# A change to a kernel

A Trainium2 kernel in raw Bass. Each change is traced through the code before it is run; then its result is given, and at the end why.

## The inputs

From the reference program:

~~~python
D_MODEL = 1024
BATCH = 1
SEQ = 2048
DEPTH = 1
CHUNK = 64
ROPE_THETA = 10000.0
A_HEADS = 8
A_KV_HEADS = 2
A_HEAD_DIM = 64
A_WINDOW = 128
A_WINDOW_CHUNKS = A_WINDOW // CHUNK
B_HEADS = 4
B_HEAD_DIM = 64
B_V_DIM = 2 * B_HEAD_DIM
Q_BLOCK = 128
N_GROUPS = 4
EXPERTS_PER_GROUP = 8
N_EXPERTS = N_GROUPS * EXPERTS_PER_GROUP
TOP_K = 2
EXPERT_FF = 512
ALPHA = (2.0 * DEPTH) ** 0.25
BETA = (8.0 * DEPTH) ** -0.25
LN_EPS = 1e-5
RMS_EPS = 1e-5
NEG_INF = -1e30
A_Q_W = A_HEADS * A_HEAD_DIM
A_KV_W = A_KV_HEADS * A_HEAD_DIM
B_QK_W = B_HEADS * 2 * B_HEAD_DIM
B_V_W = B_HEADS * B_V_DIM
GATE_W = 2 * D_MODEL
IN_SIZES = [A_Q_W, A_KV_W, A_KV_W, B_QK_W, B_QK_W, B_V_W, GATE_W]
IN_W = sum(IN_SIZES)
IN_SPLITS = [int(v) for v in np.cumsum(IN_SIZES[:-1])]
kernel_name = 'hybrid_swa_sink_diffattn_hmoe_deepnorm'
_drawn_inputs = setup_inputs
def setup_inputs(seed: int = 0) -> dict:
    key = jax.random.key(seed)
    ks = jax.random.split(key, 24)
    L, D = DEPTH, D_MODEL
    f32 = jnp.float32
    nrm = lambda k, shape, std: (jax.random.normal(k, shape, f32) * std)
    x = jax.random.normal(ks[0], (BATCH, SEQ, D), f32)
    offs = jax.random.randint(ks[1], (BATCH, 1), 0, 1024, dtype=jnp.int32)
    positions = (jnp.arange(SEQ, dtype=jnp.int32)[None, :] + offs).astype(jnp.int32)
    return {
        'x': x,
        'positions': positions,
        'w_in': nrm(ks[2], (L, D, IN_W), D ** -0.5),
        'b_gate': nrm(ks[3], (L, GATE_W), 0.02),
        'sinks': nrm(ks[4], (L, A_HEADS), 0.5),
        'lambda_q1': nrm(ks[5], (L, B_HEAD_DIM), 0.1),
        'lambda_k1': nrm(ks[6], (L, B_HEAD_DIM), 0.1),
        'lambda_q2': nrm(ks[7], (L, B_HEAD_DIM), 0.1),
        'lambda_k2': nrm(ks[8], (L, B_HEAD_DIM), 0.1),
        'subln_g': 1.0 + nrm(ks[9], (L, B_V_DIM), 0.02),
        'w_proj_a': nrm(ks[10], (L, A_Q_W, D), BETA * A_Q_W ** -0.5),
        'w_proj_b': nrm(ks[11], (L, B_V_W, D), BETA * B_V_W ** -0.5),
        'w_out': nrm(ks[12], (L, D, D), BETA * D ** -0.5),
        'ln1_g': 1.0 + nrm(ks[13], (L, D), 0.02),
        'ln1_b': nrm(ks[14], (L, D), 0.02),
        'w_group': nrm(ks[15], (L, D, N_GROUPS), D ** -0.5),
        'b_group': nrm(ks[16], (L, N_GROUPS), 0.01),
        'w_router': nrm(ks[17], (L, D, N_EXPERTS), D ** -0.5),
        'b_router': nrm(ks[18], (L, N_EXPERTS), 0.01),
        'w_gate_up': nrm(ks[19], (L, N_EXPERTS, D, 2 * EXPERT_FF), D ** -0.5),
        'w_down': nrm(ks[20], (L, N_EXPERTS, EXPERT_FF, D), BETA * EXPERT_FF ** -0.5),
        'ln2_g': 1.0 + nrm(ks[21], (L, D), 0.02),
        'ln2_b': nrm(ks[22], (L, D), 0.02),
    }
def setup_inputs(seed=0):
    import zlib
    import numpy as np
    out = dict(_drawn_inputs(seed))
    spreads = {}
    factors = {'b_gate': 8.0,
     'sinks': 200.0,
     'lambda_q1': 176.275,
     'lambda_k1': 3.495,
     'lambda_q2': 4.37,
     'lambda_k2': 5.533,
     'subln_g': 20.618,
     'b_group': 22.554,
     'b_router': 15.597,
     'ln2_g': 20.683,
     'ln2_b': 21.381,
     'w_proj_a': 4.61}
    for name, (base, spread) in spreads.items():
        noise = np.random.default_rng([zlib.crc32(name.encode()), seed]).standard_normal(out[name].shape)
        drawn = base * np.exp(spread * noise) if base else spread * noise
        out[name] = __import__('jax').numpy.asarray(drawn.astype(out[name].dtype))
    for name, factor in factors.items():
        out[name] = (out[name] * factor).astype(out[name].dtype)
    return out
~~~

## The kernel

This version passes the check below. Parts that the changes do not touch are left out, as marked.

~~~python
import math
from contextlib import ExitStack
import numpy as np
import concourse.bass as bass
from concourse import mybir
from concourse.alu_op_type import AluOpType as ALU
F32 = mybir.dt.float32
F32R = mybir.dt.float32r
I32 = mybir.dt.int32
ACT = mybir.ActivationFunctionType
AX = mybir.AxisListType
P = 128
SEQ = 2048
D = 1024
KD = D // P
NT = SEQ // P
# ... lines 17 to 21 left out
B_HEADS = 4
BV = 128
# ... lines 24 to 27 left out
ALPHA = 2.0 ** 0.25
EPS = 1e-5
# ... lines 30 to 36 left out
QKV = A_Q + 2 * A_K + 2 * B_QK + B_V
GATE = 2 * D
BANK = 512
# ... lines 40 to 42 left out
VW = A_K + B_V
MAXT = (2 * SEQ) // P + NE - 1
class Phase:
# ... lines 46 to 51 left out
        done = self.ctx.__exit__(*a)
# ... lines 53 to 56 left out
    def sb(self, name, shape, dt=F32):
        return self.ctx.enter_context(self.nc.sbuf_tensor(f"{self.name}_{name}", shape, dt))
    def ps(self, name, shape, dt=F32):
        return self.ctx.enter_context(self.nc.psum_tensor(f"{self.name}_{name}", shape, dt))
    def sem(self, name):
        self.used.append(self.nc.alloc_semaphore(f"{self.name}_{name}"))
        return self.used[-1]
    def sems(self, name, n):
        return [self.sem(f"{name}{i}") for i in range(n)]
    def block(self):
        return self.ctx.enter_context(self.nc.Block())
def settled(eng, passed):
    eng.sem_inc(passed, 1)
def f(ap):
    return ap.bitcast(F32)
# ... lines 72 to 74 left out
        block = ph.block()
        @block.gpsimd
        def _(pool):
            nc.gpsimd.memset(ident[:], 0.0).then_inc(zeroed, 1)
            pool.wait_ge(zeroed, 1)
            nc.gpsimd.affine_select(out=ident[:], in_=ident[:], compare_op=ALU.not_equal, fill=1.0, base=0,
                                    pattern=[[-1, P]], channel_multiplier=1).then_inc(made, 1)
            pool.wait_ge(made, 1)
def prepare_phase(nc, w_in, positions, inv_freq, w_hi, w_lo, cos_t, sin_t, nsin_t):
    NB = 4
# ... lines 85 to 91 left out
        raw = ph.sb("raw", [P, NB, QKV])
        pos_i = ph.sb("pos_i", [P, NT], I32)
        pos_f = ph.sb("pos_f", [P, NT])
        inv = ph.sb("inv", [P, HALF])
# ... lines 96 to 99 left out
        w_loaded, w_his, w_los = ph.sems("w_loaded", NB), ph.sem("w_his"), ph.sems("w_los", NB)
        tables_in, table_step, angles, tables = ph.sem("tables_in"), ph.sem("table_step"), ph.sems("angles", 2), ph.sem("tables")
        tmp = ph.sb("tmp", [P, NT, HALF])
        block = ph.block()
# ... lines 104 to 107 left out
        def _(pool):
            for k in POOL_LOW:
                low(pool, nc.gpsimd, k)
        @block.sync
        def _(sp):
            with nc.allow_non_contiguous_dma("one position a partition"):
                sp.dma_start(pos_i[:], positions.rearrange("b (t p) -> p (b t)", p=P)).then_inc(tables_in, 16)
            sp.dma_start(inv[:], inv_freq.to_broadcast([P, HALF])).then_inc(tables_in, 16)
            for k in range(KD):
                if k >= NB:
                    sp.wait_ge(w_los[k % NB], k // NB)
                sp.dma_start(raw[:, k % NB, :], w_in[0, k * P:(k + 1) * P, 0:QKV]).then_inc(w_loaded[k % NB], 16)
        @block.scalar
        def _(act):
            for k in range(KD):
                act.wait_ge(w_loaded[k % NB], 16 * (k // NB + 1))
                nc.scalar.activation(w_hi[:, k, 0:QKV], raw[:, k % NB, :], ACT.Copy).then_inc(w_his, 1)
            for n, (table, reduced) in enumerate(((sin_t, red), (cos_t, turns))):
                act.wait_ge(angles[n], 1)
                nc.scalar.activation(table[:], reduced[:], ACT.Sin).then_inc(tables, 1)
            act.wait_ge(tables, 2)
            nc.scalar.activation(nsin_t[:], sin_t[:], ACT.Copy, scale=-1.0).then_inc(tables, 1)
            act.wait_ge(tables, 3)
# ... lines 131 to 164 left out
def project_phase(nc, x, w_hi, w_lo, cos_t, sin_t, nsin_t, ident, xt_hi, xt_lo, qk_hi, qk_lo, v_hi, v_lo):
    HX = D // 2
    with Phase(nc, "j") as ph:
        x_in = ph.sb("x_in", [P, 2, D])
        xh = ph.sb("xh", [P, 2, D], F32R)
        xl = ph.sb("xl", [P, 2, D], F32R)
        by_cos = ph.sb("by_cos", [P, 2, BANK])
        by_sin = ph.sb("by_sin", [P, 2, BANK])
        turned = ph.sb("turned", [P, 2, BANK])
# ... lines 174 to 177 left out
        pg = [ph.ps(f"pg{j}", [P, BANK]) for j in range(5)]
        pt = [ph.ps(f"pt{j}", [P, BANK]) for j in range(2)]
        px = ph.ps("px", [P, HX])
        x_loaded = ph.sems("x_loaded", 2)
        x_turned, x_hi, x_lo, x_stored = ph.sem("x_turned"), ph.sem("x_hi"), ph.sem("x_lo"), ph.sems("x_stored", 2)
        product = ph.sems("product", 5)
        v_hi_done, v_lo_done = ph.sem("v_hi_done"), ph.sem("v_lo_done")
        scaled, rotated = ph.sem("scaled"), ph.sem("rotated")
        transposed, qk_hi_done, qk_lo_done = ph.sem("transposed"), ph.sem("qk_hi_done"), ph.sem("qk_lo_done")
        stored = ph.sem("stored")
        block = ph.block()
        ROT = [j for j, g in enumerate(GROUPS) if g[1]]
        VOFF = {1: 0, 4: A_K}
        @block.sync
        def _(sp):
            def load(t, u):
                sp.dma_start(x_in[:, u, :], x[0, bass.ts(t, P), :]).then_inc(x_loaded[u], 16)
# ... lines 195 to 269 left out
        def _(pool):
            pool.sem_inc(rotated, 2)
            with pool.Fori(0, NT) as t:
                for r in range(4):
                    n, w = 4 * t + r, GROUPS[ROT[r]][1]
                    pool.wait_ge(scaled, n + 5)
                    pool.wait_ge(transposed, n + 1)
                    nc.gpsimd.tensor_tensor(turned[:, r % 2, 0:w], by_cos[:, r % 2, 0:w], by_sin[:, r % 2, 0:w],
                                            ALU.add).then_inc(rotated, 1)
# ... lines 279 to 320 left out
        def _(dve):
# ... lines 322 to 374 left out
                low(3)
# ... lines 376 to 474 stand in the diff
    GH = A_HEADS // A_KV
    assert A_KV == 2
    UNITS = A_KV * NT
    with Phase(nc, "a") as ph:
# ... lines 479 to 488 left out
        parts = ph.sb("parts", [P, A_KV, GH, 2, HD])
        o = ph.sb("o", [P, 2, A_KV, GH, HD])
        sink = ph.sb("sink", [P, A_KV, GH])
        mx, m, nb, se, den, inv, sums, diff = (ph.sb(n, [P, A_KV, GH]) for n in
                                               ("mx", "m", "nb", "se", "den", "inv", "sums", "diff"))
        raw = ph.sb("raw", [P, 2, D])
        mask_f = ph.sb("mask_f", [P, P + 2 * W])
        mask = ph.sb("mask", [P, P + 2 * W], F32R)
        bank = [ph.ps(f"s{g}", [P, GH // 2, BANK]) for g in range(A_KV)]
        tp = ph.ps("tp", [CHUNK, GH, P])
        tc = ph.ps("tc", [P, GH, P])
        po = [ph.ps(f"o{g}", [P, GH, 2, HD]) for g in range(A_KV)]
# ... lines 501 to 503 left out
        turned, t_hi, t_lo, pv, scaled = (ph.sem(n) for n in ("turned", "t_hi", "t_lo", "pv", "scaled"))
        added, stored = ph.sem("added"), ph.sems("stored", 2)
        w_in, w_his, w_los = ph.sems("w_in", 2), ph.sem("w_his"), ph.sem("w_los")
        block = ph.block()
# ... lines 508 to 569 left out
            def low_w(n):
                pool.wait_ge(w_his, n + 1)
                nc.gpsimd.tensor_tensor(w_lo[:, n, :], raw[:, n % 2, :], f(w_hi[:, n, :]), ALU.subtract).then_inc(w_los, 1)
# ... lines 573 to 661 left out
        def _(dve):
# ... lines 663 to 683 left out
            def unit(n, k, u, g, n0, tail):
# ... lines 685 to 694 left out
                if not n0:
                    dve.wait_ge(summed, 2 * n)
                    if g:
                        scale(n - 1, k, u, 0)
                    else:
                        scale(n - 1, k - (1 - u), 1 - u, 1)
            maxima(0, 0)
            maxima(1, 1)
# ... lines 703 to 709 stand in the diff
    AHEAD = 3
    groups = [(i * P + P + BANK - 1) // BANK for i in range(NQ)]
    before = [sum(groups[:i]) for i in range(NQ + 1)]
    GB = before[NQ]
    SB = MAPS * GB
    def keys(i, g):
        return slice(g * BANK, min((g + 1) * BANK, (i + 1) * P))
    steps = [(i, g) for i in range(NQ) for g in range(groups[i])]
    first_step = before[:NQ]
    scores_at, exps_at, combine_at = [[] for _ in steps], [[] for _ in steps], [[] for _ in steps]
    for n, (i, g) in enumerate(steps):
        if i + AHEAD < NQ:
            scores_at[n] += [(i + AHEAD, g)] + ([(i + AHEAD, g + 1)] if g + 1 == groups[i] < groups[i + AHEAD] else [])
        if i:
            combine_at[max(n - 2, first_step[i - 1])].append((i, g))
# ... lines 725 to 739 stand in the diff
        mall = ph.sb("mall", [P, AHEAD + 1, MAPS])
        nb = ph.sb("nb", [P, AHEAD + 1, MAPS])
        sums = ph.sb("sums", [P, AHEAD + 1, MAPS])
        inv = ph.sb("inv", [P, AHEAD + 1, MAPS])
        coef = ph.sb("coef", [P, AHEAD + 1])
# ... lines 745 to 749 left out
        mask_f = ph.sb("mask_f", [P, 2, P])
# ... lines 751 to 757 stand in the diff
        pv, scaled, added, stored = ph.sem("pv"), ph.sem("scaled"), ph.sem("added"), ph.sems("stored", 2)
        lam_loaded, lam_step, lam_ready, mask_step = ph.sem("lam_loaded"), ph.sem("lam_step"), ph.sem("lam_ready"), ph.sem("mask_step")
        maxed, inverted, coefed = ph.sem("maxed"), ph.sem("inverted"), ph.sem("coefed")
        block = ph.block()
        @block.sync
        def _(sp):
            for n, lam in enumerate(lambdas):
                sp.dma_start(lam_in[:, n, :], lam.to_broadcast([P, HD])).then_inc(lam_loaded, 16)
            with sp.Fori(0, B_HEADS) as h:
                sp.wait_ge(scores, SB * h + 1)
                for c in range(NCH):
                    cols = slice(c * BANK, (c + 1) * BANK)
                    def part(src, piece):
                        return src[bass.ds(h + piece, 1), :, cols].rearrange("a (m p) n -> p (a m) n", m=MAPS)
                    for half, q_src in ((0, qk_hi), (1, qk_lo)):
                        at_ = slice(half * HD, (half + 1) * HD)
# ... lines 774 to 785 stand in the diff
            pool.wait_ge(mask_step, 1)
            nc.gpsimd.memset(mask_f[0:1, 0, 0:CHUNK], 1.0).then_inc(mask_step, 1)
            nc.gpsimd.memset(mask_f[0:1, 1, CHUNK:P], NEG).then_inc(mask_step, 1)
            with pool.Fori(0, B_HEADS) as h:
                for i in range(NQ):
                    pool.wait_ge(scaled, NQ * h + i + 3)
                    if i >= 2:
                        pool.wait_ge(stored[i % 2], 16 * (NQ // 2 * h + i // 2))
                    nc.gpsimd.tensor_tensor(o[:, i % 2, :], parts[:, i % 2, 0, :], parts[:, i % 2, 1, :], ALU.add).then_inc(added, 1)
                    pool.wait_ge(added, NQ * h + i + 1)
                    pool.dma_start(ob[i * P:(i + 1) * P, bass.ds(h * BV, BV)], o[:, i % 2, :]).then_inc(stored[i % 2], 16)
                for u in range(2):
                    pool.wait_ge(stored[u], 16 * (NQ // 2) * (h + 1))
        @block.tensor
# ... lines 800 to 805 stand in the diff
                diag = ks.stop == (i + 1) * P
# ... lines 807 to 818 left out
            def turn(h, i, g):
                n = before[i] + g
                pe.wait_ge(combined, GB * h + n + 1)
# ... lines 822 to 843 stand in the diff
                for i in range(AHEAD):
                    for g in range(groups[i]):
                        scores_of(h, i, g)
                turn(h, 0, 0)
# ... lines 848 to 855 stand in the diff
            act.wait_ge(lam_step, 2)
            nc.scalar.activation(lam_exp[:], lam_sum[:], ACT.Exp).then_inc(lam_ready, 1)
            def exps(h, i, m):
                u, L = i % (AHEAD + 1), (i + 1) * P
                act.wait_ge(biased, NQ * h + i + 1)
                nc.scalar.activation(sc[:, u, m, 0:L], sc[:, u, m, 0:L], ACT.Exp, bias=nb[:, u, m:m + 1],
                                     scale=SCALE, accum_out=sums[:, u, m:m + 1]).then_inc(exped, 1)
# ... lines 863 to 893 stand in the diff
            nc.vector.tensor_tensor(lam_prod[:], lam_in[:, 0:4:2, :], lam_in[:, 1:4:2, :], ALU.mult).then_inc(lam_step, 1)
# ... lines 895 to 897 left out
            nc.vector.tensor_tensor(neg_lam[:], lam_exp[:, 1:2], lam_exp[:, 0:1], ALU.subtract).then_inc(lam_step, 1)
# ... lines 899 to 917 left out
            def invert(h, i):
# ... lines 919 to 922 left out
                nc.vector.reciprocal(inv[:, u, :], sums[:, u, :]).then_inc(inverted, 1)
            def weigh(h, i):
                u, k = i % (AHEAD + 1), NQ * h + i
                dve.wait_ge(inverted, k + 1)
                nc.vector.scalar_tensor_tensor(coef[:, u:u + 1], inv[:, u, 1:2], neg_lam[:], sums[:, u, 0:1],
# ... lines 928 to 942 stand in the diff
                        copies(h, i, g)
                    maximum(h, i)
                    bias(h, i)
                invert(h, 0)
                weigh(h, 0)
                combine(h, 0, 0)
# ... lines 949 to 955 stand in the diff
                        invert(h, j)
                    for j in copied_blocks:
                        bias(h, j)
# ... lines 959 to 962 left out
# ... lines 963 to 968 stand in the diff
        gt = ph.sb("gt", [P, 2, GATE])
        xin = ph.sb("xin", [P, 2, D])
# ... lines 971 to 973 left out
        pa = ph.sb("pa", [P, D])
        pb = ph.sb("pb", [P, D])
        y = ph.sb("y", [P, 2, D])
# ... lines 977 to 983 stand in the diff
        sd, rs = ph.sb("sd", [P, 1]), ph.sb("rs", [P, 1])
        pt = ph.ps("pt", [P, D])
        psa, psb, psw = ph.ps("psa", [P, D]), ph.ps("psb", [P, D]), ph.ps("psw", [P, D])
        passed = ph.sem("passed")
        vec_in, vec_step = ph.sem("vec_in"), ph.sem("vec_step")
# ... lines 989 to 993 left out
        gated_a, gated_b, mixed, y_done = (ph.sem(n) for n in ("gated_a", "gated_b", "mixed", "y_done"))
        var_done, sd_done, centred, affine = (ph.sem(n) for n in ("var_done", "sd_done", "centred", "affine"))
        out_step, stored = ph.sem("out_step"), ph.sems("stored", 2)
        block = ph.block()
# ... lines 998 to 1017 left out
            def load_x(t, u):
                sp.dma_start(xin[:, u, :], x[0, bass.ts(t, P), :]).then_inc(xin_in[u], 16)
# ... lines 1020 to 1035 left out
        def _(pe):
# ... lines 1037 to 1048 left out
            def step(t, k, u):
# ... lines 1050 to 1066 left out
                if is_tile(t - 1):
                    if is_tile(t - 2):
                        pe.wait_ge(y_done, t - 1)
                    product(psw, mh, ml, range(KD), KA + KB, w_done)
            pe.wait_ge(normed, 1)
            turn(oin[:, 0, :], ab_turned)
# ... lines 1073 to 1079 stand in the diff
                act.wait_ge(squared, t + 1)
                nc.scalar.activation(rt[:], ss[:], ACT.Sqrt, bias=eps[:], scale=1.0 / BV).then_inc(rooted, 1)
# ... lines 1082 to 1084 left out
            def step(t, k, u):
                if is_tile(t - 1):
                    act.wait_ge(m_turned, t)
                    nc.scalar.activation(mh[:], pt[:], ACT.Copy).then_inc(m_hi, 1)
                if is_tile(t + 1):
# ... lines 1090 to 1096 stand in the diff
                    act.wait_ge(affine, t - 1)
                    act.dma_start(x1[bass.ts(t - 2, P), :], y[:, u, :]).then_inc(stored[u], 16)
# ... lines 1099 to 1101 left out
            for u in range(2):
                act.wait_ge(stored[u], 16 * (NT // 2 + 1))
# ... lines 1104 to 1109 stand in the diff
                    pool.wait_ge(centred, t - 1)
                    nc.gpsimd.tensor_tensor(y[:, u, :], y[:, u, :], gam[:], ALU.mult).then_inc(out_step, 1)
                    pool.wait_ge(out_step, t - 1)
                    nc.gpsimd.tensor_tensor(y[:, u, :], y[:, u, :], bet[:], ALU.add).then_inc(affine, 1)
                if is_tile(t):
                    pool.wait_ge(gated_b, t + 1)
                    nc.gpsimd.tensor_tensor(pa[:], pa[:], pb[:], ALU.add).then_inc(mixed, 1)
            over_steps(pool, step)
        @block.vector
# ... lines 1119 to 1125 stand in the diff
                b = oin[:, u, A_Q:]
                dve.wait_ge(oin_in[u], 32 * (k + 1))
                nc.vector.tensor_tensor(pb[:, 0:B_V], b, b, ALU.mult).then_inc(rms_step, 1)
# ... lines 1129 to 1136 left out
            def low_ab(t):
                dve.wait_ge(ab_hi, t + 1)
                nc.vector.tensor_tensor(abl[:], pt[:], f(abh[:]), ALU.subtract).then_inc(ab_lo, 1)
            def norm(t, k, u):
# ... lines 1141 to 1147 stand in the diff
                dve.wait_ge(norm_step, 2 * t + 1)
                settled(dve, passed)
                nc.vector.bn_aggr(mv[:], st[:]).then_inc(var_done, 1)
                dve.wait_ge(sd_done, t + 1)
# ... lines 1152 to 1154 left out
            def step(t, k, u):
# ... lines 1156 to 1161 left out
                    norm(t - 2, k - 1, u)
# ... lines 1163 to 1171 stand in the diff
            low_ab(0)
            over_steps(dve, step)
def route_phase(nc, ident, x1, w_group, b_group, w_router, b_router, slots, wts, bounds, slot_token, raw, load_raw):
    NL = NG + NE
    B = BANK // P
    NBATCH = NT // B
    with Phase(nc, "r") as ph:
        xin = ph.sb("xin", [P, B, D])
        th = ph.sb("th", [P, 2, KD, B * P], F32R)
        tl = ph.sb("tl", [P, 2, KD, B * P], F32R)
# ... lines 1182 to 1192 left out
        gm, km, z, pg, m1, m2, e2, rr = (ph.sb(n, [P, NT, 1]) for n in ("gm", "km", "z", "pg", "m1", "m2", "e2", "rr"))
        gk, gsel, gexp = (ph.sb(n, [P, NT, NG]) for n in ("gk", "gsel", "gexp"))
        el, ek, sel1, sel2, el2 = (ph.sb(n, [P, NT, EPG]) for n in ("el", "ek", "sel1", "sel2", "el2"))
        o1, o2, both, wide = (ph.sb(n, [P, NT, NG, EPG]) for n in ("o1", "o2", "both", "wide"))
        before = ph.sb("before", [P, NT + 1, NE])
        place = ph.sb("place", [P, NT, NE])
# ... lines 1199 to 1202 left out
        pt = ph.ps("pt", [P, 2, D])
# ... lines 1204 to 1208 left out
        loaded, w_loaded, consts, split = ph.sems("loaded", B), ph.sem("w_loaded"), ph.sem("consts"), ph.sem("split")
        turned, t_hi, t_lo, product, logits = (ph.sem(n) for n in ("turned", "t_hi", "t_lo", "product", "logits"))
        chain, exp_in, exp_out, counted, zeroed, scattered = (ph.sem(n) for n in ("chain", "exp_in", "exp_out", "counted", "zeroed", "scattered"))
        placed, raw_in = ph.sem("placed"), ph.sem("raw_in")
        block = ph.block()
        @block.sync
        def _(sp):
            with nc.allow_non_contiguous_dma("short rows of the router's weights"):
                sp.dma_start(wr[:, :, 0:NG], w_group[0].rearrange("(k p) n -> p k n", p=P)).then_inc(w_loaded, 16)
                sp.dma_start(wr[:, :, NG:], w_router[0].rearrange("(k p) n -> p k n", p=P)).then_inc(w_loaded, 16)
            sp.dma_start(br[:, 0:NG], b_group.to_broadcast([P, NG])).then_inc(w_loaded, 16)
            sp.dma_start(br[:, NG:], b_router.to_broadcast([P, NE])).then_inc(w_loaded, 16)
            sp.wait_ge(consts, 7)
            sp.dma_start(slot_token.rearrange("(t p) n -> t (p n)", p=P), zero[:]).then_inc(zeroed, 16)
            with sp.Fori(0, NBATCH) as i:
                for u in range(B):
                    sp.wait_ge(turned, B * i + u + 1)
                    sp.dma_start(xin[:, u, :], x1[bass.ts(B * i + u, P), :]).then_inc(loaded[u], 16)
            for n in range(raw.shape[1]):
                load_raw(sp, raw, 0, n).then_inc(raw_in, 16)
            sp.wait_ge(raw_in, 16 * raw.shape[1])
# ... lines 1230 to 1392 left out
def expert_phase(nc, ident, x1, slot_token, bounds, raw, load_raw, ys):
    EARLY = 4
# ... lines 1395 to 1399 left out
    HP = FF // PIECES
    HX = D // 2
# ... lines 1402 to 1405 left out
        xh = ph.sb("xh", [P, D], F32R)
        xl = ph.sb("xl", [P, D], F32R)
# ... lines 1408 to 1417 left out
        py, px = ph.ps("py", [P, D]), ph.ps("px", [P, HX])
        phh = [ph.ps(f"phh{p}", [P, BANK]) for p in range(PIECES)]
        passed = ph.sem("passed")
        tab_in, tab_turned, tab_done = ph.sem("tab_in"), ph.sem("tab_turned"), ph.sem("tab_done")
        raw_in = ph.sems("raw_in", NS)
        w_hi, w_lo, w_lo_pool = ph.sem("w_hi"), ph.sem("w_lo"), ph.sem("w_lo_pool")
# ... lines 1424 to 1426 left out
        down_done, y_out, stored = ph.sem("down_done"), ph.sem("y_out"), ph.sem("stored")
        zeroed, rest = ph.sem("zeroed"), ph.sem("rest")
        block = ph.block()
# ... lines 1430 to 1450 left out
        def _(sp):
            sp.dma_start(tab[:], slot_token.rearrange("(t p) n -> t (p n)", p=P)).then_inc(tab_in, 16)
            sp.wait_ge(zeroed, 1)
            n = all_tiles(sp)
            with sp.Fori(0, n) as _g:
                sp.sem_inc(rest, 16)
            with sp.Fori(n, MAXT + 1) as g:
                sp.dma_start(ys[bass.ts(g, P), :], zero[:]).then_inc(rest, 16)
            with sp.Fori(0, NE - 1) as e:
                for s in range(NS):
                    wait_low(sp, e, s)
                    load_raw(sp, raw, e + 1, s).then_inc(raw_in[s], 16)
            sp.wait_ge(rest, (MAXT + 1) * 16)
# ... lines 1464 to 1662 left out
def combine_phase(nc, x1, ys, slots, wts, ln_g, ln_b, out):
    NB = 4
    with Phase(nc, "o") as ph:
        xin, y1, y2, z = (ph.sb(n, [P, NB, D]) for n in ("xin", "y1", "y2", "z"))
# ... lines 1667 to 1669 left out
        st, mv = ph.sb("st", [P, NB, 2, 6]), ph.sb("mv", [P, NB, 2])
        sd, rs, shift = (ph.sb(n, [P, NB]) for n in ("sd", "rs", "shift"))
        eps = ph.sb("eps", [P, 1])
        passed = ph.sem("passed")
        vec_in, eps_set, loaded = ph.sem("vec_in"), ph.sem("eps_set"), ph.sems("loaded", NB)
        picked, got = ph.sem("picked"), ph.sems("got", NB)
        scaled, weighed, first_in, summed, counted = (ph.sem(n) for n in ("scaled", "weighed", "first_in", "summed", "counted"))
        var_done, sd_done, inverted, shifted, normed, times, finished = (
            ph.sem(n) for n in ("var_done", "sd_done", "inverted", "shifted", "normed", "times", "finished"))
        stored = ph.sems("stored", NB)
        block = ph.block()
# ... lines 1681 to 1691 left out
        def _(sp):
            for src, dst in ((ln_g, gam), (ln_b, bet)):
                sp.dma_start(dst[:], src.to_broadcast([P, D])).then_inc(vec_in, 16)
            for b in range(NB):
                sp.sem_inc(stored[b], 16)
            def step(t, of):
                if of(0):
                    b, k = of(0)
                    if of(NB):
                        sp.wait_ge(scaled, t - NB + 1)
                    sp.dma_start(xin[:, b, :], x1[bass.ts(t, P), :]).then_inc(loaded[b], 16)
                if of(4):
                    b, k = of(4)
                    sp.wait_ge(finished, t - 3)
                    sp.dma_start(out[0, bass.ts(t - 4, P), :], z[:, b, :]).then_inc(stored[b], 16)
            over_steps(sp, step)
            for b in range(NB):
                sp.wait_ge(stored[b], 16 * (NT // NB + 1))
# ... lines 1710 to 1785 left out
def program(nc, a, out, phases=99):
    def dram(name, shape):
        return nc.dram_tensor(name, shape, F32, kind="Internal").ap()
    xt_hi, xt_lo = dram("xt_hi", (NT, P, D)), dram("xt_lo", (NT, P, D))
    qk_hi, qk_lo = dram("qk_hi", (NPIECE, P, SEQ)), dram("qk_lo", (NPIECE, P, SEQ))
    v_hi, v_lo = dram("v_hi", (NT, P, VW)), dram("v_lo", (NT, P, VW))
    gates = dram("gates", (SEQ, GATE))
    with ExitStack() as ctx:
        ident = ctx.enter_context(nc.sbuf_tensor("ident", [P, P], F32))
        constants_phase(nc, ident, None)
        with Phase(nc, "qkv") as ph:
            w_hi = ph.sb("w_hi", [P, KD, QKV], F32R)
            w_lo = ph.sb("w_lo", [P, KD, QKV], F32R)
# ... lines 1799 to 1807 stand in the diff
        with Phase(nc, "mw") as ph:
            w_hi = ph.sb("w_hi", [P, len(w_slices), D], F32R)
            w_lo = ph.sb("w_lo", [P, len(w_slices), D], F32R)
            window_attention_phase(nc, a["sinks"], ident, qk_hi, qk_lo, v_hi, v_lo, oa, w_slices, w_hi, w_lo)
# ... lines 1812 to 1821 left out
            raw = ph.sb("raw", [P, KD + FF // P, D])
# ... lines 1823 to 1844 left out
~~~

## The check

Each version is built for the chip and then run in the instruction-level simulator with its race detector on. The run must end, and the outputs must be finite and agree with the reference within bounds. A version can fail by a data race, a semaphore race, a deadlock, NaN or inf, wrong values, a read of memory that it has not written, or a refusal by the build. The simulator fills memory that was never written with NaN and refuses most reads of bytes that still belong to an earlier tile.

## Change 1, to the kernel above

~~~diff
--- before.py
+++ after.py
@@ -376,99 +376,6 @@
             low_x(0, 0, 0)
             low_x(0, 0, 1)
             over_tiles(dve, tile)
-def gates_phase(nc, w_in, b_gate, xt_hi, xt_lo, gates):
-    with Phase(nc, "g") as ph:
-        raw = ph.sb("raw", [P, 2, GATE])
-        w_hi = ph.sb("w_hi", [P, KD, GATE], F32R)
-        w_lo = ph.sb("w_lo", [P, KD, GATE], F32R)
-        xh = ph.sb("xh", [P, 2, D], F32R)
-        xl = ph.sb("xl", [P, 2, D], F32R)
-        bias = ph.sb("bias", [P, GATE])
-        out = ph.sb("out", [P, GATE])
-        pg = [ph.ps(f"pg{j}", [P, BANK]) for j in range(8)]
-        w_loaded, w_his, w_los = ph.sems("w_loaded", 2), ph.sem("w_his"), ph.sem("w_los")
-        x_loaded, b_loaded = ph.sems("x_loaded", 2), ph.sem("b_loaded")
-        product, biased, gated, stored = ph.sem("product"), ph.sem("biased"), ph.sem("gated"), ph.sem("stored")
-        block = ph.block()
-        NG4 = GATE // BANK
-        @block.sync
-        def _(sp):
-            def load(t, u):
-                sp.dma_start(f(xh[:, u, :]), xt_hi[bass.ds(t, 1)]).then_inc(x_loaded[u], 16)
-                sp.dma_start(f(xl[:, u, :]), xt_lo[bass.ds(t, 1)]).then_inc(x_loaded[u], 16)
-            for u in range(2):
-                load(u, u)
-            with sp.Fori(0, KD // 2) as i:
-                for w in range(2):
-                    k = 2 * i + w
-                    sp.wait_ge(w_los, k + 1)
-                    sp.dma_start(raw[:, w, :], w_in[0, bass.ts(k, P), QKV:QKV + GATE]).then_inc(w_loaded[w], 16)
-            sp.dma_start(bias[:], b_gate.to_broadcast([P, GATE])).then_inc(b_loaded, 16)
-            with sp.Fori(1, NT // 2) as i:
-                for u in range(2):
-                    t = 2 * i + u
-                    sp.wait_ge(product, NG4 * (t - 1))
-                    load(t, u)
-        @block.tensor
-        def _(pe):
-            for u in range(2):
-                pe.wait_ge(x_loaded[u], 32)
-            for k in range(KD):
-                pe.wait_ge(w_los, 3 + k)
-                ks = slice(k * P, (k + 1) * P)
-                for u in range(2):
-                    for j in range(NG4):
-                        cs, bank = slice(j * BANK, (j + 1) * BANK), pg[4 * u + j]
-                        nc.tensor.matmul(bank[:], xh[:, u, ks], w_hi[:, k, cs], start=(k == 0), stop=False)
-                        nc.tensor.matmul(bank[:], xl[:, u, ks], w_hi[:, k, cs], start=False, stop=False)
-                        last = nc.tensor.matmul(bank[:], xh[:, u, ks], w_lo[:, k, cs], start=False, stop=(k == KD - 1))
-                        if k == KD - 1:
-                            last.then_inc(product, 1)
-            with pe.Fori(1, NT // 2) as i:
-                for u in range(2):
-                    t = 2 * i + u
-                    pe.wait_ge(x_loaded[u], 32 * (i + 1))
-                    for j in range(NG4):
-                        pe.wait_ge(biased, NG4 * t + j + 1)
-                        bank = pg[4 * u + j]
-                        for k in range(KD):
-                            ks, cs = slice(k * P, (k + 1) * P), slice(j * BANK, (j + 1) * BANK)
-                            nc.tensor.matmul(bank[:], xh[:, u, ks], w_hi[:, k, cs], start=(k == 0), stop=False)
-                            nc.tensor.matmul(bank[:], xl[:, u, ks], w_hi[:, k, cs], start=False, stop=False)
-                            last = nc.tensor.matmul(bank[:], xh[:, u, ks], w_lo[:, k, cs], start=False, stop=(k == KD - 1))
-                        last.then_inc(product, 1)
-        @block.vector
-        def _(dve):
-            dve.sem_inc(w_los, 2)
-            dve.sem_inc(biased, 2 * NG4)
-            with dve.Fori(0, KD) as k:
-                dve.wait_ge(w_his, k + 1)
-                nc.vector.tensor_tensor(w_lo[:, bass.ds(k, 1), :], raw[:, bass.ds(k % 2, 1), :],
-                                        f(w_hi[:, bass.ds(k, 1), :]), ALU.subtract).then_inc(w_los, 1)
-            dve.wait_ge(b_loaded, 16)
-            with dve.Fori(0, NT // 2) as i:
-                for u in range(2):
-                    for j in range(NG4):
-                        t = 2 * i + u
-                        dve.wait_ge(product, NG4 * t + j + 1)
-                        if j == 0:
-                            dve.wait_ge(stored, 16 * (t + 1))
-                        at = slice(j * BANK, (j + 1) * BANK)
-                        nc.vector.tensor_tensor(out[:, at], pg[4 * u + j][:], bias[:, at], ALU.add).then_inc(biased, 1)
-        @block.scalar
-        def _(act):
-            act.sem_inc(stored, 16)
-            with act.Fori(0, KD // 2) as i:
-                for w in range(2):
-                    k = 2 * i + w
-                    act.wait_ge(w_loaded[w], 16 * (i + 1))
-                    nc.scalar.activation(w_hi[:, bass.ds(k, 1), :], raw[:, w:w + 1, :], ACT.Copy).then_inc(w_his, 1)
-            with act.Fori(0, NT) as t:
-                act.wait_ge(biased, NG4 * t + 3 * NG4)
-                nc.scalar.activation(out[:], out[:], ACT.Sigmoid).then_inc(gated, 1)
-                act.wait_ge(gated, t + 1)
-                act.dma_start(gates[bass.ts(t, P), :], out[:]).then_inc(stored, 16)
-            act.wait_ge(stored, 16 * (NT + 1))
 def window_attention_phase(nc, sinks, ident, qk_hi, qk_lo, v_hi, v_lo, oa, w_slices, w_hi, w_lo):
     assert len(w_slices) == NT
     W = CHUNK + P
@@ -703,7 +610,7 @@
             over_tiles(dve, unit)
             dve.wait_ge(summed, 2 * UNITS)
             scale(UNITS - 1, NT // 2 - 1, 1, 1)
-def diff_attention_phase(nc, lambdas, ident, qk_hi, qk_lo, v_hi, v_lo, ob):
+def diff_attention_phase(nc, w_in, b_gate, xt_hi, xt_lo, gates, lambdas, ident, qk_hi, qk_lo, v_hi, v_lo, ob):
     MAPS = 2
     NQ = SEQ // P
     NCH = SEQ // BANK
@@ -725,15 +632,33 @@
     for i in range(1, NQ):
         exps_at[max(first_step[i - 1] - 1, 0)].append((i, 0))
         exps_at[first_step[i - 1]].append((i, 1))
+    FIRST = 4
+    load = [0] * FIRST + [2 * P + keys(*steps[n]).stop - keys(*steps[n]).start for n in range(FIRST, GB)]
+    done = [sum(load[:n]) for n in range(GB + 1)]
+    unit_of = [min(NT * (2 * done[n] + load[n]) // (2 * done[GB]), NT - 1) if n >= FIRST else None for n in range(GB)]
+    assert [u for n, u in enumerate(unit_of) if n >= FIRST and u != unit_of[n - 1]] == list(range(NT))
+    PASSES = 3 * KD
+    slots_of = [[(n, half) for n in range(GB) for half in range(2) if unit_of[n] == u] for u in range(NT)]
+    gate_at = {}
+    for u in range(NT):
+        for q, place in enumerate(slots_of[u]):
+            gate_at[place] = range(PASSES * q // len(slots_of[u]), PASSES * (q + 1) // len(slots_of[u]))
+    ended_at = [[u for u in range(NT) if slots_of[u][-1][0] == n] for n in range(GB)]
+    SPLIT = 2
     with Phase(nc, "b") as ph:
         qs = ph.sb("qs", [P, MAPS, SEQ], F32R)
         kh = ph.sb("kh", [P, MAPS, SEQ], F32R)
         kl = ph.sb("kl", [P, MAPS, SEQ], F32R)
         vhl = ph.sb("vhl", [P, NT, 2, BV], F32R)
         sc = ph.sb("sc", [P, AHEAD + 1, MAPS, SEQ])
-        at = ph.sb("at", [P, SEQ])
-        th = ph.sb("th", [P, SEQ], F32R)
-        tl = ph.sb("tl", [P, SEQ], F32R)
+        at = ph.sb("at", [P, 2, BANK])
+        th = ph.sb("th", [P, 2, BANK], F32R)
+        tl = ph.sb("tl", [P, 2, BANK], F32R)
+        g_raw = ph.sb("g_raw", [P, 2, BANK])
+        g_wh, g_wl = ph.sb("g_wh", [P, KD, BANK], F32R), ph.sb("g_wl", [P, KD, BANK], F32R)
+        g_xh, g_xl = ph.sb("g_xh", [P, 2, D], F32R), ph.sb("g_xl", [P, 2, D], F32R)
+        g_bias = ph.sb("g_bias", [P, BANK])
+        g_out = ph.sb("g_out", [P, 2, BANK])
         parts = ph.sb("parts", [P, 2, 2, BV])
         o = ph.sb("o", [P, 2, BV])
         mx = ph.sb("mx", [P, AHEAD + 1, MAPS, NCH])
@@ -751,7 +676,10 @@
         mask = ph.sb("mask", [P, 2, P], F32R)
         bank = [ph.ps(f"s{j}", [P, BANK]) for j in range(4)]
         pt = [ph.ps(f"t{j}", [P, BANK]) for j in range(2)]
-        po = [ph.ps(f"o{j}", [P, 2 * BV]) for j in range(2)]
+        po = ph.ps("po", [P, 2, 2 * BV])
+        pg = ph.ps("pg", [P, BANK])
+        g_raw_in, g_x_in, g_bias_in, g_stored = ph.sems("g_raw_in", 2), ph.sems("g_x_in", 2), ph.sem("g_bias_in"), ph.sems("g_stored", 2)
+        g_w_hi, g_w_lo, g_product, g_biased, g_done = (ph.sem(n) for n in ("g_w_hi", "g_w_lo", "g_product", "g_biased", "g_done"))
         qk_loaded, v_loaded = ph.sems("qk_loaded", NCH), ph.sems("v_loaded", NCH)
         scores, copied, biased, exped = ph.sem("scores"), ph.sem("copied"), ph.sem("biased"), ph.sem("exped")
         combined, turned, t_hi, t_lo = ph.sem("combined"), ph.sem("turned"), ph.sem("t_hi"), ph.sem("t_lo")
@@ -774,12 +702,29 @@
                         sp.dma_start(f(qs[at_, :, cols]), part(q_src, 5)).then_inc(qk_loaded[c], 16)
                         sp.dma_start(f(kh[at_, :, cols]), part(qk_hi, 9)).then_inc(qk_loaded[c], 16)
                         sp.dma_start(f(kl[at_, :, cols]), part(qk_lo, 9)).then_inc(qk_loaded[c], 16)
+                def load_w(k):
+                    sp.wait_ge(g_w_lo, KD * h + k + 1)
+                    sp.dma_start(g_raw[:, k % 2, :], w_in[0, k * P:(k + 1) * P, bass.ds(h * BANK + QKV, BANK)]).then_inc(g_raw_in[k % 2], 16)
+                def load_x(t):
+                    sp.wait_ge(g_product, NT * h + t + 1)
+                    sp.dma_start(f(g_xh[:, t % 2, :]), xt_hi[t]).then_inc(g_x_in[t % 2], 16)
+                    sp.dma_start(f(g_xl[:, t % 2, :]), xt_lo[t]).then_inc(g_x_in[t % 2], 16)
+                load_w(0)
+                load_w(1)
+                load_x(0)
                 sp.wait_ge(pv, NQ * h + 1)
                 for c in range(NCH):
                     ts = slice(4 * c, 4 * c + 4)
                     vc = bass.ds(h * BV + A_K, BV)
                     sp.dma_start(f(vhl[:, ts, 0, :]), v_hi[ts, :, vc].rearrange("t p n -> p t n")).then_inc(v_loaded[c], 16)
                     sp.dma_start(f(vhl[:, ts, 1, :]), v_lo[ts, :, vc].rearrange("t p n -> p t n")).then_inc(v_loaded[c], 16)
+                load_x(1)
+                sp.wait_ge(g_biased, NT * h + 1)
+                sp.dma_start(g_bias[:], b_gate[:, bass.ds(h * BANK, BANK)].to_broadcast([P, BANK])).then_inc(g_bias_in, 16)
+                for k in range(2, KD):
+                    load_w(k)
+                for t in range(2, NT):
+                    load_x(t)
         @block.gpsimd
         def _(pool):
             nc.gpsimd.memset(mask_f[:], 0.0).then_inc(mask_step, 1)
@@ -800,6 +745,7 @@
         def _(pe):
             pe.sem_inc(scores, 1)
             pe.sem_inc(pv, 1)
+            pe.sem_inc(g_product, 2)
             pe.wait_ge(mask_step, 4)
             def scores_of(h, i, g):
                 ks = keys(i, g)
@@ -822,22 +768,37 @@
                 pe.wait_ge(t_lo, GB * h + n + 1)
                 ks = keys(i, g)
                 for c in range(ks.start, ks.stop, P):
-                    last = nc.tensor.transpose(pt[n % 2][:, c - ks.start:c - ks.start + P], at[:, c:c + P], ident[:])
+                    last = nc.tensor.transpose(pt[n % 2][:, c - ks.start:c - ks.start + P], at[:, n % 2, c - ks.start:c - ks.start + P], ident[:])
                 last.then_inc(turned, 1)
+            def gate(h, n, half):
+                u = unit_of[n]
+                for q in gate_at.get((n, half), ()):
+                    k, part = q // 3, q % 3
+                    if q == 0:
+                        pe.wait_ge(g_x_in[u % 2], 32 * (NT // 2 * h + u // 2 + 1))
+                        pe.wait_ge(g_biased, NT * h + u + 1)
+                    if u == 0 and part == 0:
+                        pe.wait_ge(g_w_lo, KD * h + k + 3)
+                    ks = slice(k * P, (k + 1) * P)
+                    x_side, w_side = (g_xl if part == 1 else g_xh)[:, u % 2, ks], (g_wl if part == 2 else g_wh)[:, k, :]
+                    last = nc.tensor.matmul(pg[:], x_side, w_side, start=(q == 0), stop=(q == PASSES - 1))
+                    if q == PASSES - 1:
+                        last.then_inc(g_product, 1)
             def values_of(h, i, g):
-                pe.wait_ge(t_lo, GB * h + before[i] + g + 3)
+                n = before[i] + g
+                pe.wait_ge(t_lo, GB * h + n + 3)
                 ks = keys(i, g)
                 if g == 0:
                     pe.wait_ge(scaled, NQ * h + i + 1)
                 if i % 4 == 0 and ks.stop == (i + 1) * P:
                     pe.wait_ge(v_loaded[g], 32 * (h + 1))
                 for c in range(ks.start, ks.stop, P):
-                    b, bs = c // P, slice(c, c + P)
+                    b, bs = c // P, slice(c - ks.start, c - ks.start + P)
                     if b:
-                        nc.tensor.matmul(po[i % 2][:, 0:BV], tl[:, bs], vhl[:, b, 0, :], start=False, stop=False)
-                    last = nc.tensor.matmul(po[i % 2][:], th[:, bs], vhl[:, b].rearrange("p s d -> p (s d)"), start=(b == 0), stop=(0 < b == i))
+                        nc.tensor.matmul(po[:, i % 2, 0:BV], tl[:, n % 2, bs], vhl[:, b, 0, :], start=False, stop=False)
+                    last = nc.tensor.matmul(po[:, i % 2, :], th[:, n % 2, bs], vhl[:, b].rearrange("p s d -> p (s d)"), start=(b == 0), stop=(0 < b == i))
                     if not b:
-                        last = nc.tensor.matmul(po[i % 2][:, 0:BV], tl[:, bs], vhl[:, b, 0, :], start=False, stop=(b == i))
+                        last = nc.tensor.matmul(po[:, i % 2, 0:BV], tl[:, n % 2, bs], vhl[:, b, 0, :], start=False, stop=(b == i))
                 if ks.stop == (i + 1) * P:
                     last.then_inc(pv, 1)
             with pe.Fori(0, B_HEADS) as h:
@@ -848,8 +809,10 @@
                 for n, (i, g) in enumerate(steps):
                     for made in scores_at[n]:
                         scores_of(h, *made)
+                    gate(h, n, 0)
                     if n + 1 < GB:
                         turn(h, *steps[n + 1])
+                    gate(h, n, 1)
                     values_of(h, i, g)
         @block.scalar
         def _(act):
@@ -863,31 +826,50 @@
             def high(h, i, g):
                 n, ks = before[i] + g, keys(i, g)
                 act.wait_ge(turned, GB * h + n + 1)
-                if i and groups[i - 1] == 1 and g == 0:
-                    act.wait_ge(pv, NQ * h + i + 1)
-                nc.scalar.activation(th[:, ks], pt[n % 2][:, 0:ks.stop - ks.start], ACT.Copy).then_inc(t_hi, 1)
+                nc.scalar.activation(th[:, n % 2, 0:ks.stop - ks.start], pt[n % 2][:, 0:ks.stop - ks.start], ACT.Copy).then_inc(t_hi, 1)
             def finish(h, i):
                 act.wait_ge(inverted, NQ * h + i + 1)
                 act.wait_ge(pv, NQ * h + i + 2)
                 if i >= 2:
                     act.wait_ge(added, NQ * h + i - 1)
-                nc.scalar.activation(parts[:, i % 2].rearrange("p s d -> p (s d)"), po[i % 2][:], ACT.Copy, scale=inv[:, i % (AHEAD + 1), 0:1]).then_inc(scaled, 1)
+                nc.scalar.activation(parts[:, i % 2].rearrange("p s d -> p (s d)"), po[:, i % 2, :], ACT.Copy, scale=inv[:, i % (AHEAD + 1), 0:1]).then_inc(scaled, 1)
+            def high_w(h, k):
+                if k == 0:
+                    act.wait_ge(g_product, NT * h + 2)
+                act.wait_ge(g_raw_in[k % 2], 16 * (KD // 2 * h + k // 2 + 1))
+                nc.scalar.activation(g_wh[:, k, :], g_raw[:, k % 2, :], ACT.Copy).then_inc(g_w_hi, 1)
+            def gate_out(h, u):
+                act.wait_ge(g_biased, NT * h + u + 2)
+                nc.scalar.activation(g_out[:, u % 2, :], g_out[:, u % 2, :], ACT.Tanh, scale=0.5).then_inc(g_done, 1)
+                act.wait_ge(g_done, NT * h + u + 1)
+                act.dma_start(gates[u * P:(u + 1) * P, bass.ds(h * BANK, BANK)], g_out[:, u % 2, :]).then_inc(g_stored[u % 2], 16)
             act.wait_ge(lam_step, 4)
+            for u in range(2):
+                act.sem_inc(g_stored[u], 16)
             with act.Fori(0, B_HEADS) as h:
                 for m in range(MAPS):
                     exps(h, 0, m)
                 for n, (i, g) in enumerate(steps):
                     high(h, i, g)
+                    for k in range(SPLIT * n, min(SPLIT * n + SPLIT, KD)):
+                        high_w(h, k)
                     for taken in exps_at[n]:
                         exps(h, *taken)
                     if i and g == 0:
                         finish(h, i - 1)
+                    for u in ended_at[n - 1] if n else ():
+                        gate_out(h, u)
                 finish(h, NQ - 1)
+                gate_out(h, NT - 1)
                 act.wait_ge(added, NQ * (h + 1))
+            for u in range(2):
+                act.wait_ge(g_stored[u], 16 * (NT // 2 * B_HEADS + 1))
         @block.vector
         def _(dve):
             dve.sem_inc(copied, 4)
             dve.sem_inc(t_lo, 2)
+            dve.sem_inc(g_w_lo, 2)
+            dve.sem_inc(g_biased, 1)
             dve.wait_ge(mask_step, 3)
             nc.vector.tensor_copy(mask[:], mask_f[:]).then_inc(mask_step, 1)
             dve.wait_ge(lam_loaded, 64)
@@ -928,15 +910,25 @@
                                                ALU.mult, ALU.mult).then_inc(coefed, 1)
                 dve.wait_ge(coefed, k + 1)
             def combine(h, i, g):
-                u, ks = i % (AHEAD + 1), keys(i, g)
-                if i and g < groups[i - 1]:
-                    dve.wait_ge(turned, GB * h + before[i - 1] + g + 1)
-                nc.vector.scalar_tensor_tensor(at[:, ks], sc[:, u, 1, ks], coef[:, u:u + 1], sc[:, u, 0, ks],
+                u, ks, n = i % (AHEAD + 1), keys(i, g), before[i] + g
+                if n >= 2:
+                    dve.wait_ge(turned, GB * h + n - 1)
+                nc.vector.scalar_tensor_tensor(at[:, n % 2, 0:ks.stop - ks.start], sc[:, u, 1, ks], coef[:, u:u + 1], sc[:, u, 0, ks],
                                                ALU.mult, ALU.add).then_inc(combined, 1)
             def low(h, i, g):
                 n, ks = before[i] + g, keys(i, g)
                 dve.wait_ge(t_hi, GB * h + n + 1)
-                nc.vector.tensor_tensor(tl[:, ks], pt[n % 2][:, 0:ks.stop - ks.start], f(th[:, ks]), ALU.subtract).then_inc(t_lo, 1)
+                nc.vector.tensor_tensor(tl[:, n % 2, 0:ks.stop - ks.start], pt[n % 2][:, 0:ks.stop - ks.start],
+                                        f(th[:, n % 2, 0:ks.stop - ks.start]), ALU.subtract).then_inc(t_lo, 1)
+            def low_w(h, k):
+                dve.wait_ge(g_w_hi, KD * h + k + 1)
+                nc.vector.tensor_tensor(g_wl[:, k, :], g_raw[:, k % 2, :], f(g_wh[:, k, :]), ALU.subtract).then_inc(g_w_lo, 1)
+            def gate_bias(h, u):
+                if u == 0:
+                    dve.wait_ge(g_bias_in, 16 * (h + 1))
+                dve.wait_ge(g_product, NT * h + u + 3)
+                dve.wait_ge(g_stored[u % 2], 16 * (NT // 2 * h + u // 2 + 1))
+                nc.vector.tensor_tensor(g_out[:, u % 2, :], pg[:], g_bias[:], ALU.add).then_inc(g_biased, 1)
             with dve.Fori(0, B_HEADS) as h:
                 for i in range(AHEAD):
                     for g in range(groups[i]):
@@ -949,7 +941,11 @@
                 copied_blocks = []
                 for n, (i, g) in enumerate(steps):
                     begun = [j for j, c in combine_at[n] if c == 0]
+                    for u in ended_at[n - 1] if n else ():
+                        gate_bias(h, u)
                     low(h, i, g)
+                    for k in range(SPLIT * n, min(SPLIT * n + SPLIT, KD)):
+                        low_w(h, k)
                     for j in copied_blocks:
                         maximum(h, j)
                     for j in begun:
@@ -963,6 +959,7 @@
                     for made in scores_at[n]:
                         copies(h, *made)
                     copied_blocks = [j for j, c in scores_at[n] if c == groups[j] - 1]
+                gate_bias(h, NT - 1)
 def merge_phase(nc, ident, w_hi, w_lo, oa, ob, gates, x, subln_g, ln_g, ln_b, x1):
     KA, KB = A_Q // P, B_V // P
     with Phase(nc, "m") as ph:
@@ -977,7 +974,7 @@
         gam = ph.sb("gam", [P, D])
         bet = ph.sb("bet", [P, D])
         sg = ph.sb("sg", [P, BV])
-        eps = ph.sb("eps", [P, 1])
+        eps, eps_x = ph.sb("eps", [P, 1]), ph.sb("eps_x", [P, 1])
         ss, rt, ri = (ph.sb(n, [P, B_HEADS]) for n in ("ss", "rt", "ri"))
         st = ph.sb("st", [P, 2, 6])
         mv = ph.sb("mv", [P, 2])
@@ -1073,7 +1070,7 @@
             over_steps(pe, step)
         @block.scalar
         def _(act):
-            act.wait_ge(vec_step, 2)
+            act.wait_ge(vec_step, 3)
             for u in range(2):
                 act.sem_inc(stored[u], 16)
             def root(t):
@@ -1090,7 +1087,7 @@
                     root(t + 1)
                 if is_tile(t - 2):
                     act.wait_ge(var_done, t - 1)
-                    nc.scalar.activation(sd[:], mv[:, 1:2], ACT.Sqrt, bias=eps[:]).then_inc(sd_done, 1)
+                    nc.scalar.activation(sd[:], mv[:, 1:2], ACT.Sqrt, bias=eps_x[:]).then_inc(sd_done, 1)
                 if is_tile(t + 1):
                     high_ab(t + 1)
                 if is_tile(t - 2):
@@ -1104,6 +1101,7 @@
         @block.gpsimd
         def _(pool):
             nc.gpsimd.memset(eps[:], EPS).then_inc(vec_step, 1)
+            nc.gpsimd.memset(eps_x[:], EPS / (ALPHA * ALPHA)).then_inc(vec_step, 1)
             pool.wait_ge(vec_in, 48)
             def step(t, k, u):
                 if is_tile(t - 2):
@@ -1119,7 +1117,7 @@
         def _(dve):
             dve.wait_ge(vec_in, 48)
             nc.vector.tensor_scalar(sg[:], sg[:], 1.0 - LAM_INIT, None, ALU.mult).then_inc(vec_step, 1)
-            dve.wait_ge(vec_step, 2)
+            dve.wait_ge(vec_step, 3)
             def heads(ap):
                 return ap.rearrange("p (h d) -> p h d", h=B_HEADS)
             def rms(t, k, u):
@@ -1141,7 +1139,7 @@
                 dve.wait_ge(w_done, t + 1)
                 dve.wait_ge(xin_in[u], 16 * (k + 1))
                 dve.wait_ge(stored[u], 16 * (k + 1))
-                nc.vector.scalar_tensor_tensor(y[:, u, :], xin[:, u, :], ALPHA, psw[:], ALU.mult, ALU.add).then_inc(y_done, 1)
+                nc.vector.scalar_tensor_tensor(y[:, u, :], psw[:], 0.5 / ALPHA, xin[:, u, :], ALU.mult, ALU.add).then_inc(y_done, 1)
                 dve.wait_ge(y_done, t + 1)
                 nc.vector.bn_stats(st[:, 0, :], y[:, u, 0:BANK])
                 nc.vector.bn_stats(st[:, 1, :], y[:, u, BANK:]).then_inc(norm_step, 1)
@@ -1163,9 +1161,9 @@
                 if is_tile(t):
                     dve.wait_ge(a_done, t + 1)
                     dve.wait_ge(gt_in[u], 16 * (k + 1))
-                    nc.vector.tensor_tensor(pa[:], psa[:], gt[:, u, 0:D], ALU.mult).then_inc(gated_a, 1)
+                    nc.vector.scalar_tensor_tensor(pa[:], gt[:, u, 0:D], 1.0, psa[:], ALU.add, ALU.mult).then_inc(gated_a, 1)
                     dve.wait_ge(b_done, t + 1)
-                    nc.vector.tensor_tensor(pb[:], psb[:], gt[:, u, D:], ALU.mult).then_inc(gated_b, 1)
+                    nc.vector.scalar_tensor_tensor(pb[:], gt[:, u, D:], 1.0, psb[:], ALU.add, ALU.mult).then_inc(gated_b, 1)
                 if is_tile(t + 1):
                     low_ab(t + 1)
             rms(0, 0, 0)
@@ -1799,9 +1797,8 @@
             cos_t, sin_t, nsin_t = (ph.sb(n, [P, NT, HALF]) for n in ("cos", "sin", "nsin"))
             prepare_phase(nc, a["w_in"], a["positions"], a["inv_freq"], w_hi, w_lo, cos_t, sin_t, nsin_t)
             project_phase(nc, a["x"], w_hi, w_lo, cos_t, sin_t, nsin_t, ident, xt_hi, xt_lo, qk_hi, qk_lo, v_hi, v_lo)
-        gates_phase(nc, a["w_in"], a["b_gate"], xt_hi, xt_lo, gates)
         ob = dram("ob", (SEQ, B_V))
-        diff_attention_phase(nc, [a["lambda_q1"], a["lambda_k1"], a["lambda_q2"], a["lambda_k2"]], ident, qk_hi, qk_lo, v_hi, v_lo, ob)
+        diff_attention_phase(nc, a["w_in"], a["b_gate"], xt_hi, xt_lo, gates, [a["lambda_q1"], a["lambda_k1"], a["lambda_q2"], a["lambda_k2"]], ident, qk_hi, qk_lo, v_hi, v_lo, ob)
         oa = dram("oa", (SEQ, A_Q))
         x1 = dram("x1", (SEQ, D))
         w_slices = [(a[w], k) for w in ("w_proj_a", "w_proj_b", "w_out") for k in range(a[w].shape[1] // P)]
~~~

### Trace

1. Hunks in order.
- `gates_phase` is removed with its buffers, eight banks and semaphores.
- `diff_attention_phase` takes the gate operands; tables `unit_of`, `gate_at`, `ended_at`, `SPLIT = 2`.
- `at`, `th`, `tl` become `[P, 2, BANK]` rings on `n % 2`; new SBUF `g_raw`, `g_wh`, `g_wl`, `g_xh`, `g_xl`, `g_bias`, `g_out`.
- `po` goes from two PSUM tensors to one `[P, 2, 2 * BV]`; new `pg`; new `g_*` semaphores.
- SP: `load_w`, `load_x`, bias load.
- PE: `g_product` preset 2, `turn` and `values_of` reindexed, `gate`.
- ACT: `high` loses its `pv` wait, `finish` reads `po[:, i % 2, :]`, `high_w`, `gate_out` (Tanh, scale 0.5).
- DVE: presets `g_w_lo` 2, `g_biased` 1; `combine` wait changed; `low_w`, `gate_bias`.
- Merge: `eps_x`, `vec_step` 3, rescaled residual, `(gt + 1) * ps`.
- `program` drops the call.

2. Step tables. `groups` = 1,1,1,1,2,2,2,2,3,3,3,3,4,4,4,4; `before` = 0,1,2,3,4,6,8,10,12,15,...; `GB` = 40. `load` per step from n = 4 is 256 plus the key width: widths for i = 4..15 sum to 128 × 126 = 16128, plus 36 × 256 = 9216, total 25344, or 1584 per unit. Every load is at most 768, so midpoints move by less than 1584 and no unit is skipped. The first midpoint, 384, gives 0; the last, 25344 − 384, gives 15. The assert holds. Midpoints for n = 4, 5, 6, 7 are 384, 960, 1536, 2176, so unit 0 holds steps 4 to 6, six slots of four passes.

3. PSUM space. Banks: `bank` 4, `pt` 2, `po` 2 × 256 × 4 = 2048 bytes, `pg` 2048 bytes. That is 8 banks of 2 KiB, exactly full. The new `po` is one bank per partition: half 0 at bytes 0 to 1023, half 1 at 1024 to 2047, all 128 partitions in both.

4. SBUF space. Freed: three tiles from 8 to 4 KiB, 12 KiB. Added: 4 + 16 + 16 + 8 + 8 + 2 + 4 = 58 KiB. Printed total: `qs`, `kh`, `kl` 48, `vhl` 16, `sc` 64, rings 12, gates 58, `parts` 2, `o` 1, masks 2, `ident` 0.5, near 204 KiB, within 5 KiB of about 208. In bytes: 49152 + 16384 + 65536 + 12288 + 59392 + 2048 + 1024 + 2048 + 512 = 208384; `mx` 128, four of 32, `coef` 16 give 208656. The limit is about 212,800, leaving about 4,100. The lambda tiles are declared in lines left out; `lam_in` of four rows of `HD` = 64 is 1024 bytes and `lam_prod` 512, which fit.

5. Are the two halves of `po` kept apart in time? The reader is `finish(h, i)`: waits `inverted`, `act.wait_ge(pv, NQ * h + i + 2)`, then reads `po[:, i % 2, :]` and increments `scaled`. The writer is `values_of(h, i, g)`, guarded at `g == 0` by `pe.wait_ge(scaled, NQ * h + i + 1)`.
The preset of `scaled` is not printed but follows from Pool: `pool.wait_ge(scaled, NQ * h + i + 3)` precedes the read of `parts` that `finish(h, i)` writes, so `finish(0, 0)` brings it to 3 and the preset is 2. PE's wait for block i is thus met by `finish(i - 2)`, the previous user of the same half. Nothing there waits for `finish(i - 1)`.

6. First trips, h = 0. Step n = 1 is (1, 0). ACT runs `high(0, 1, 0)`, `high_w` for k = 2, 3, its `exps`, then `finish(0, 0)`, reading half 0. PE's `values_of(0, 1, 0)` waits `t_lo >= 4` (preset 2 plus `low` of steps 0 and 1) and `scaled >= 2`, met by the preset. `low` of step 1 waits only `t_hi >= 2`, from `high(0, 1, 0)`, which precedes `finish(0, 0)`. Earlier in PE's step, `turn` of step 2 waits `combined` and `t_lo`, and `scores_of` serves block 4; no printed chain from these passes through `finish(0, 0)`. So PE's matmuls into half 1 and ACT's read of half 0 have no order. In the other direction `finish(0, 0)` needs only `pv >= 2`, from block 0.
The Trainium skill, page PSUM — Partial Sum Buffer, states that two engines on the same bank and quadrant at once collide even at disjoint columns, and that guards must be by bank, not address. Previously the halves were separate tensors. The same gap recurs at i = 5 (`scaled >= 6` is `finish(3)`, against `finish(4)`) and at i = 15. This is an unordered TensorE write and ScalarE read in one bank.

7. Written-bits in `po`. `start=(b == 0)` clears the bits of the whole bank. MATMULs run in program order, and block i − 1 finishes all its groups before block i starts, so no open group loses its bits; the old data stays readable. `pg` is a separate bank, so the interleaved gate group survives.

8. Ring `th`, `tl`. `high` of step n overwrites slot `n % 2`, last read by `values_of` of step n − 2. It waits `turned >= n + 1`; `turn(n)` is issued in step n − 1, after `values_of(n - 2)`, and transposes are matmuls completing in order. The dropped `pv` wait is covered. `low` follows through `t_hi`.

9. Ring `at`. `combine` for n waits `turned >= n - 1`, the transpose of step n − 2, same slot. For n = 0, 1 at h > 0: DVE's `low` of steps 38 and 39 waited `t_hi`, which waited `turned`; that closes it. `combine` for m sits at step m − 2 or later, after `low` of that step, so `turn(m - 2)` is already done.

10. Gate weights. `load_w(k)` waits `g_w_lo >= 8h + k + 1`: k = 0, 1 pass on the preset, k = 2 needs `low_w(0)`, last reader of slot 0. `high_w(h, 0)` waits `g_product >= 16h + 2`, all earlier products, which also covers `g_wl` through `g_w_hi`. PE waits `g_w_lo >= 8h + k + 3`, that is `low_w(k)`. SP issues the `v` loads before `load_w(2)`, so step 0 is not starved. No cycle.

11. Gate outputs. `load_x(t)` needs product t − 2, same slot. Pass 0 waits `g_biased >= u + 1`, the read of `pg` for u − 1, placed by DVE one step after that unit ends and before `low`; PE meets it in the same step. `gate_bias` waits `g_product >= u + 3` and `g_stored` for u − 2. Final count: 16 × (32 + 1), matching 32 stores per slot plus the preset. The bias reload waits all of the prior head's `gate_bias`.

12. Merge. tanh(z/2) + 1 = 2 sigmoid(z), so `psw` doubles; `y = psw * 0.5 / ALPHA + x` is the old value over ALPHA, and `eps_x = EPS / ALPHA²` keeps the norm equal. `vec_step` gets two memsets and one DVE increment, and both waits are for the full 3. Each new `scalar_tensor_tensor` has one PSUM input.

13. Weighing. Space fits narrowly, counts agree, the arithmetic is equivalent. The one fault found is step 6: missing order between `values_of(0, 1, 0)` and `finish(0, 0)` in the single bank of `po`, present at every block boundary. The forecast is a PSUM bank conflict reported as a race at step 1 of head 0; a detector tracking only byte addresses would let the version pass.

Verdict before the run: it fails with a data race (chance of passing: 15 in 100).

### Result

The version failed with a data race.

~~~text
PsumBankConflict: PSUM bank conflict (core 0): PE WRITE(b_po) and the earlier Activation READ(b_po) both use PSUM bank 6, partitions 0-31, and nothing orders them: the earlier instruction is Activation instruction #218 and engine PE is only synchronized with Activation instructions through #216.
Prior Instruction I-3638 : ACT Activation wait:S[b_pv]>=R[Activation_tmp_3597] out=[dt.float32@b_parts_set:[[512, 128], [1, 256]]] in=[dt.float32@b_po_set:[[512, 128], [1, 256]], 0, dt.float32@b_inv_set:[[8, 128], [1, 1]], 0] func=ActivationFunctionType.Copy  update:S[b_scaled]++1
Current Instruction I-2110 :  PE Matmult wait:S[b_scaled]>=R[PE_tmp_2107] out=[dt.float32@b_po_set+256:[[512, 128], [1, 256]]] in=[dt.float32r@b_vhl_set:[[4096, 128], [1, 256]], dt.float32r@b_th_set+512:[[1024, 128], [1, 128]]] start_tensor_calc=True stop_tensor_calc=False tile_size=(128, 128) tile_position=(0, 0) 
~~~

## Trying a fix

Step 6 found it: PE's Matmult at `b_po_set+256` is `values_of` of an odd block, Activation #218 is `finish` reading `b_po`, and PE is synchronized only through #216. Both use bank 6. The wait before each block must count `finish` of block i - 1: `NQ * h + i + 2`.

~~~diff
--- before.py
+++ after.py
@@ -790,5 +790,5 @@
                 ks = keys(i, g)
                 if g == 0:
-                    pe.wait_ge(scaled, NQ * h + i + 1)
+                    pe.wait_ge(scaled, NQ * h + i + 2)
                 if i % 4 == 0 and ks.stop == (i + 1) * P:
                     pe.wait_ge(v_loaded[g], 32 * (h + 1))
~~~

With `scaled` preset to 2, the count i + 2 is reached by `finish` of block i - 1, and block 0 of head 0 still passes. The risk is a cycle, but that `finish` follows only `high`, `high_w` and `exps` of its own step, which need PE work issued before `values_of`. `finish` also waits for `pv`, so the reverse order holds. A second hidden fault in the gate counts is the remaining doubt. Chance of passing: 88 in 100.

The patched version passed the check.

The run confirms that `NQ * h + i + 2` orders the bank and makes no cycle in the simulator; the patched version was not run on a chip. The patch cures the fault and gives up the overlap of `finish(h, i - 1)` with the next block's matmuls, so the second half of `po` buys none. The forecast's "of its own step" fails for `finish(h, NQ - 1)`, which stands after the step loop. The preset of 2 rests on left-out lines.

## Why change 1 failed

The rule is the one on the Trainium skill's page PSUM — Partial Sum Buffer: two engines in one bank and quadrant collide even at disjoint columns. A chip is harmed when they overlap: status 1004 and mostly wrong data for the reader. The earlier kernel had the same wait, but its halves were separate PSUM tensors, likely in separate banks.

The trace in hindsight. Step 6 decided it, on the counts of steps 3 and 5.

Step 6, "needs only `pv >= 2`": `finish(0, 0)` also waits `inverted >= 1`.

Step 13, "present at every block boundary": it holds for i = 1 to 15 of a head. Block 0 of the next head was already ordered, since ACT waits `added` before the next `high`, and PE waits `t_lo`.

Step 4 (lambda tiles), step 5 (preset of `scaled`) and step 9 (place of `combine`) rested on left-out lines.

The failing run settles that the checker tracks banks, and that the assert and the space totals pass the build. The patched version's pass shows that the check finds no second fault behind the first.

To carry over. When two PSUM tensors of a double buffer are merged into one to free a bank, compute whether both halves fall in the same 2 KiB bank and share a quadrant of 32 partitions. If they do, every access to them by one engine must be ordered with every access by another: the matmul's wait must cover the latest reader in that bank and quadrant, not only the last reader of its own half, and a reader must not run beside matmuls into the other half.
